# A change to a kernel

A Trainium2 kernel in raw Bass. Each change is traced through the code before it is run; then its result is given, and at the end why.

## The inputs

From the reference program:

~~~python
D_MODEL = 1024
BATCH = 1
SEQ = 1024
DEPTH = 2
MEM_LEN = 256
A_HEADS = 8
A_HEAD_DIM = 64
IDX_HEADS = 4
IDX_DIM = 64
TOPK_MAX = 256
B_HEADS = 4
B_QK_DIM = 64
B_V_DIM = 2 * B_QK_DIM
MIX_WIDTH = A_HEADS * A_HEAD_DIM + B_HEADS * B_V_DIM
MEM_HEADS = 4
MEM_HEAD_DIM = D_MODEL // MEM_HEADS
D_FF = 2816
CONV_WIDTH = 3
ROPE_THETA = 500000.0
ROPE_FRACTION = 4
Q_BLOCK = 128
EPS = 1e-6
SPLITS = (A_HEADS * A_HEAD_DIM, A_HEAD_DIM, A_HEAD_DIM,
          IDX_HEADS * IDX_DIM, IDX_DIM, IDX_HEADS,
          2 * B_HEADS * B_QK_DIM, 2 * B_HEADS * B_QK_DIM, B_HEADS * B_V_DIM)
IN_WIDTH = sum(SPLITS)
kernel_name = 'hybrid_dsa_diffattn_convglu_trunk'
_drawn_inputs = setup_inputs
def setup_inputs(seed: int = 0) -> dict:
    key = jax.random.key(seed)
    ks = jax.random.split(key, 24)
    f32 = jnp.float32
    def nrm(k, shape, scale):
        return jax.random.normal(k, shape, f32) * scale
    def gain(k, shape):
        return 1.0 + 0.02 * jax.random.normal(k, shape, f32)
    offset = jax.random.randint(ks[2], (BATCH, 1), 0, 1024, dtype=jnp.int32)
    positions = offset + jnp.arange(SEQ, dtype=jnp.int32)[None, :]
    return {
        'x': nrm(ks[0], (BATCH, SEQ, D_MODEL), 1.0),
        'mem': nrm(ks[1], (BATCH, MEM_LEN, D_MODEL), 1.0),
        'positions': positions,
        'mix_norm_g': gain(ks[3], (DEPTH, D_MODEL)),
        'w_in': nrm(ks[4], (DEPTH, D_MODEL, IN_WIDTH), D_MODEL ** -0.5),
        'lambda_q1': nrm(ks[5], (DEPTH, B_QK_DIM), 0.1),
        'lambda_k1': nrm(ks[6], (DEPTH, B_QK_DIM), 0.1),
        'lambda_q2': nrm(ks[7], (DEPTH, B_QK_DIM), 0.1),
        'lambda_k2': nrm(ks[8], (DEPTH, B_QK_DIM), 0.1),
        'diff_norm_g': gain(ks[9], (DEPTH, B_V_DIM)),
        'w_out': nrm(ks[10], (DEPTH, MIX_WIDTH, D_MODEL), MIX_WIDTH ** -0.5),
        'mem_attn_norm_g': gain(ks[11], (DEPTH, D_MODEL)),
        'mem_norm_g': gain(ks[12], (DEPTH, D_MODEL)),
        'w_q_mem': nrm(ks[13], (DEPTH, D_MODEL, D_MODEL), D_MODEL ** -0.5),
        'w_kv_mem': nrm(ks[14], (DEPTH, D_MODEL, 2 * D_MODEL), D_MODEL ** -0.5),
        'w_o_mem': nrm(ks[15], (DEPTH, D_MODEL, D_MODEL), D_MODEL ** -0.5),
        'ffn_norm_g': gain(ks[16], (DEPTH, D_MODEL)),
        'w_gate_up': nrm(ks[17], (DEPTH, D_MODEL, 2 * D_FF), D_MODEL ** -0.5),
        'conv_w': nrm(ks[18], (DEPTH, CONV_WIDTH, D_FF), CONV_WIDTH ** -0.5),
        'conv_b': nrm(ks[19], (DEPTH, D_FF), 0.02),
        'w_down': nrm(ks[20], (DEPTH, D_FF, D_MODEL), D_FF ** -0.5),
        'final_norm_g': gain(ks[21], (D_MODEL,)),
    }
def setup_inputs(seed=0):
    import zlib
    import numpy as np
    out = dict(_drawn_inputs(seed))
    spreads = {}
    factors = {'diff_norm_g': 3.555,
     'mem_attn_norm_g': 8.0,
     'mem_norm_g': 8.0,
     'ffn_norm_g': 3.036,
     'conv_b': 4.238,
     'final_norm_g': 2.742}
    for name, (base, spread) in spreads.items():
        noise = np.random.default_rng([zlib.crc32(name.encode()), seed]).standard_normal(out[name].shape)
        drawn = base * np.exp(spread * noise) if base else spread * noise
        out[name] = __import__('jax').numpy.asarray(drawn.astype(out[name].dtype))
    for name, factor in factors.items():
        out[name] = (out[name] * factor).astype(out[name].dtype)
    return out
~~~

## The kernel

This version passes the check below. Parts that the changes do not touch are left out, as marked.

~~~python
from contextlib import ExitStack
import math
import numpy as np
import concourse.bass as bass
from concourse import mybir
DEPTH, T, D, MEM, F = 2, 1024, 1024, 256, 2816
P = 128
KC = D // P
NB = T // P
HALF = 512
A_HEADS, DH, I_HEADS, B_HEADS = 8, 64, 4, 4
TOPK = 256
EPS = 1e-6
NEG = -1.0e30
FG = [6, 6, 5, 5]
NF = F // P
SEL = [qb for qb in range(NB) if (qb + 1) * P > TOPK]
SO = [P * qb * (qb + 1) // 2 for qb in range(NB)]
SC_W = P * NB * (NB + 1) // 2
C_QA, C_KA, C_QI, C_KI = 0, 512, 640, 896
C_QB, C_KB, C_VB = 964, 1476, 1988
IN_W = 2500
G_MIX, G_MQ, G_MK, G_FF, G_DIFF = 0, 8, 16, 24, 32
G_CB, G_CW, G_LAM = 33, 33 + NF, 33 + 4 * NF
G_W = G_LAM + 4 * DH
# ... lines 26 to 41 left out
UNITS = weight_units()
U_AT = {(k, i): n for n, (k, i, _, _) in enumerate(UNITS)}
F0 = [sum(FG[:g]) for g in range(len(FG))]
def rotary_tile(n):
    kinds = [u[0] for u in UNITS[:n + 1]]
    return sum(k in ROTARY for k in kinds) - 1 if kinds[-1] in ROTARY else None
ROTARY = ("ki", "qi", "ka", "qb", "kb", "qa")
N_PROJ = U_AT["qa", 3] + 1
I_AFTER = U_AT["vb", 0]
P2 = list(range(I_AFTER + 1, N_PROJ))
ROUNDS = {n: 2 if UNITS[n][0] == "vb" else 1 for n in P2}
LEFT = 32 - sum(ROUNDS.values())
B_ROUNDS = {(h, qb): int((h * NB + qb + 1) * LEFT / 32) - int((h * NB + qb) * LEFT / 32) for h in range(B_HEADS) for qb in range(NB)}
def b_events():
    ev = []
    late = []
    for u in range(B_HEADS * NB):
        h, qb = divmod(u, NB)
        ev += [("S", h, qb, 0), ("S", h, qb, 1)] + late
        late = []
        if u:
            ph, pq = divmod(u - 1, NB)
            ev.append(("T", ph, pq))
            if pq % 4 == 3:
                late = [("V", ph, pq // 4)]
    h = B_HEADS - 1
    return ev + [("T", h, NB - 1), ("V", h, 1)]
def a_units():
    return [(qb, g) for qb in range(NB) for g in range(2)]
def layer_jobs():
    j = [("ssq", 0)]
    for n in range(N_PROJ):
        j.append(("unit", n))
        j += {"qi": [("TW",)] if UNITS[n][1] == 0 else [], "ka": [("TVA",)], "vb": [("TVB", UNITS[n][1])]}.get(UNITS[n][0], [])
        if n == I_AFTER:
            j += [("I", qb, h) for qb in SEL for h in range(I_HEADS)]
    j += b_events() + [("DSS",)] + [("DB", h) for h in range(B_HEADS)]
    for ev in a_events():
        j += {"S": [("SA", *ev[1:], i) for i in range(4)], "T": a_transposes(*ev[1:]), "V": [("VA", *ev[1:])]}[ev[0]]
    o = U_AT["out", 0]
    j += [("unit", o + m) for m in range(5)] + [("TM0", 0), ("TM0", 1)] + [("unit", o + m) for m in range(5, KC)]
    km = U_AT["km", 0]
    j += [("unit", km), ("unit", km + 1), ("ssq", 1)] + [("unit", km + m) for m in range(2, 16)] + [("TVM", 0), ("TVM", 1)]
    j += [("unit", U_AT["qm", m]) for m in range(KC)]
    j += [("SM", 0, 0), ("SM", 0, 1)]
    for h in range(4):
        if h < 3:
            j += [("SM", h + 1, 0), ("SM", h + 1, 1)]
        j += [("TM", h, 0), ("TM", h, 1), ("VM", h, 0), ("VM", h, 1)]
    j += [("unit", U_AT["om", m]) for m in range(KC)] + [("ssq", 2)]
    j += [("unit", n) for n in range(U_AT["gate", 0], len(UNITS))]
    return j
def a_events():
    un = a_units()
    ev = []
    for v in range(len(un) + 2):
        if v < len(un):
            ev.append(("S",) + un[v])
        if v >= 2:
            ev.append(("V",) + un[v - 2])
        if 1 <= v <= len(un):
            ev.append(("T",) + un[v - 1])
    return ev
def a_transposes(qb, g):
    return [("TA", qb, g, k) for k in range(0, qb + 1, 2)]
JOBS = layer_jobs()
J = {name: n for n, name in enumerate(JOBS)}
assert len(J) == len(JOBS)
SETS = 4
BY_VEC, BY_ACT = SEL[:3], SEL[3:]
TAB_STEPS = 13
def program(nc, x, mem, pos, cols, gfin, w_in, w_out, w_q, w_kv, w_o, w_gu, w_dn, ident_in, vecs_in, cmask_in, h_spill, qk_spill, v_spill, out):
    f32, f32r, i32, u32, u8 = (mybir.dt.float32, mybir.dt.float32r, mybir.dt.int32, mybir.dt.uint32, mybir.dt.uint8)
    ALU, ACT, AX = mybir.AluOpType, mybir.ActivationFunctionType, mybir.AxisListType
    ctx = ExitStack()
    with ctx:
        base = (nc.sbuf_base + 63) // 64 * 64
        def at(name, shape, dt, off):
            return nc.alloc_sbuf_tensor_at(name, shape, dt, offset=base + off)
        KB = 1024
        XH, XL, RING, TAB, HB, AB = 0, 32 * KB, 64 * KB, 88 * KB, 96 * KB, 128 * KB
        AB_W = 18464
        CONST = AB + AB_W * 4
# ... lines 125 to 138 left out
        q_idx = at("q_idx", [P, 4, T], f32r, HB)
        k_idx = at("k_idx", [P, 2, T], f32r, HB + 16 * KB)
        relu_b = at("relu_b", [P, 2, T], f32, HB + 24 * KB)
        stack_at = [HB, XL]
        q_b = [at(f"q_b{s}", [P, 2, T], f32r, stack_at[s]) for s in range(2)]
        k_b = [at(f"k_b{s}", [P, 2, 2, T], f32r, stack_at[s] + 8 * KB) for s in range(2)]
        v_b = [at(f"v_b{s}", [P, T], f32, HB + 24 * KB + 4 * KB * s) for s in range(2)]
        out_b = at("out_b", [P, B_HEADS, T], f32, XH)
        pt_b = at("pt_b", [P, NB, HALF], f32, XH + 16 * KB)
        off = [0]
        def ab(name, shape, dt=f32, start=None):
            if start is not None:
                off[0] = start
            w = int(np.prod(shape[1:]))
            t = at(name, shape, dt, AB + off[0] * 4)
            off[0] += w
            assert off[0] <= AB_W, (name, off[0])
            return t
        score = ab("score", [P, SC_W], start=0)
        va = ab("va", [P, NB, DH])
        wi = ab("wi", [P, NB, I_HEADS])
        xb_at = off[0]
        xbuf = ab("xbuf", [P, 3, T])
        qa_at = off[0]
        q_a = ab("q_a", [P, A_HEADS, T], f32r)
        k_a = ab("k_a", [P, 2, T], f32r)
        rot = ab("rot", [P, T], start=qa_at)
        swp = ab("swp", [P, T])
        vf = ab("vf", [P, T])
        rt = ab("rt", [P, T])
        t_hi = ab("t_hi", [P, T], f32r)
        t_lo = ab("t_lo", [P, T], f32r)
        vt = ab("vt", [P, T])
        tie = ab("tie", [P, T], start=xb_at)
        rank = ab("rank", [P, T])
        d_sq = ab("d_sq", [P, T])
# ... lines 175 to 202 left out
        def cst(name, shape, dt=f32):
            t = at(name, shape, dt, coff[0])
            coff[0] += (int(np.prod(shape[1:])) * (1 if dt == u8 else 4) + 31) // 32 * 32
            return t
        ident_r, cmask_r = cst("ident_r", [P, P], f32r), cst("cmask_r", [P, P], f32r)
        ident, cmask = ident_r[:, :].bitcast(f32), cmask_r[:, :].bitcast(f32)
# ... lines 209 to 216 left out
        lam_s, lam_e, lam = cst("lam_s", [P, 2]), cst("lam_e", [P, 2]), cst("lam", [P, 1])
# ... lines 218 to 225 left out
        mxb, nbb, smb, rcb = (cst(n, [P, 2, 2]) for n in ("mxb", "nbb", "smb", "rcb"))
# ... lines 227 to 231 left out
        ps = [ctx.enter_context(nc.psum_tensor(f"ps{s}", [P, T], f32)) for s in range(SETS)]
        sems = {}
        def sem(name):
            sems[name] = ctx.enter_context(nc.semaphore(name))
            return sems[name]
# ... lines 237 to 256 left out
        def bank(job):
            return ps[J[job] % SETS]
        def wait_full(eng, job):
            eng.wait_ge(full[J[job] % SETS], J[job] // SETS + 1)
        def wait_drained(eng, job):
            eng.wait_ge(drained[J[job] % SETS], J[job] // SETS + 1)
        def full_of(job):
            return full[J[job] % SETS]
        def drained_of(job):
            return drained[J[job] % SETS]
        def rotary_rows(n):
            return slice(0, DH) if UNITS[n][0] in ("ki", "ka") else slice(0, P)
        def dsq(h):
            return (tie, d_sq)[h % 2][:, :]
        block = ctx.enter_context(nc.Block())
        LAST = JOBS[-1]
        @block.sync
        def _(sp):
            for tb in range(NB):
                sp.dma_start(tok_in[:, tb, :], x[0, tb * P:(tb + 1) * P, :]).then_inc(in_dma, 16)
            sp.wait_ge(layer_end, 4)
            for s in per_layer:
# ... lines 279 to 310 left out
        def _(pool):
            def split_lo(n):
                s, (_, _, kc, c) = n % 2, UNITS[n]
                pool.wait_ge(hi_done, n + 1)
                if n >= 2:
                    wait_full(pool, ("unit", n - 2))
                w = kc * c
                nc.gpsimd.tensor_tensor(w_lo[s][:, 0:w], raw[s][:, 0:w], w_hi[s][:, 0:w].bitcast(f32), ALU.subtract).then_inc(lo_done, 1)
            def rope(n, rows):
                r = rotary_tile(n)
                wait_drained(pool, ("unit", n))
                nc.gpsimd.tensor_tensor(swp[rows, :], swp[rows, :], sin_t[rows, :], ALU.mult).then_inc(pool_step, 1)
                pool.wait_ge(pool_step, r + 1)
                if r:
                    pool.wait_ge(qlo_done, r)
                nc.gpsimd.tensor_tensor(rt[rows, :], rot[rows, :], swp[rows, :], ALU.add).then_inc(rope_done, 1)
# ... lines 327 to 339 left out
        def _(act):
            A = nc.scalar.activation
            def split_hi(n):
                if n >= len(UNITS):
                    return
                s, (_, _, kc, c) = n % 2, UNITS[n]
                act.wait_ge(w_dma[s], 16 * (n // 2 + 1))
                if n >= 2:
                    wait_full(act, ("unit", n - 2))
                A(w_hi[s][:, 0:kc * c], raw[s][:, 0:kc * c], ACT.Copy).then_inc(hi_done, 1)
            def square(i, k):
                if k >= 3:
                    act.wait_ge(acc_done, 7 * i + k - 2)
                if k == 0 and i:
                    act.wait_ge(acc_done, 7 * i)
                    wait_full(act, ("ssq", i - 1))
                A(acc[:, :] if k == 0 else sq[:, k % 2, :], h_t[:, k, :], ACT.Square).then_inc(sq_done, 1)
            def root(job):
                wait_full(act, job)
                A(rstd[:, :], bank(job)[:, :], ACT.Sqrt, scale=1.0 / D, bias=eps[:, 0:1]).then_inc(drained_of(job), 1)
            def evacuate_t(h, qb):
                job, c = ("T", h, qb), qb % 4
                wait_full(act, job)
                if c == 0 and (h or qb):
                    wait_full(act, ("V", h, 0) if qb else ("V", h - 1, 1))
                A(pt_b[:, 0:qb + 1, c * P:(c + 1) * P], bank(job)[:, 0:(qb + 1) * P].rearrange("p (k q) -> p k q", q=P),
                  ACT.Copy).then_inc(drained_of(job), 1)
            rounds = [0]
            def count_above():
                r = rounds[0] = rounds[0] + 1
                act.wait_ge(above_done, r)
                a = 0
                for b, qb in enumerate(BY_ACT):
                    w = (qb + 1) * P
                    A(above[:, a:a + w], above[:, a:a + w], ACT.Copy,
                      accum_out=cnt_act[:, b:b + 1]).then_inc(count_done, 1)
                    a += w
# ... lines 377 to 393 left out
            with act.Fori(0, DEPTH) as L:
# ... lines 395 to 409 left out
                def spill_parts(n):
                    r, rows = rotary_tile(n), rotary_rows(n)
                    act.wait_ge(rope_done, r + 1)
                    if r:
                        act.wait_ge(hi_out, 16 * r)
                    A(t_hi[rows, :], rt[rows, :], ACT.Copy).then_inc(qhi_done, 1)
                    act.wait_ge(qhi_done, r + 1)
                    act.dma_start(qk_spill[r, 0, rows, :], t_hi[rows, :].bitcast(f32)).then_inc(hi_out, 16)
                    act.wait_ge(qlo_done, r + 1)
                    act.dma_start(qk_spill[r, 1, rows, :], t_lo[rows, :].bitcast(f32)).then_inc(lo_out, 16)
                def load_queries(dst, r, done):
                    for part in range(2):
                        act.dma_start(dst[DH * part:DH * part + DH, :, :].bitcast(f32),
                                      qk_spill[r, part, :, :].rearrange("(c r) t -> r c t", r=DH)).then_inc(done, 16)
                def load_keys(dst, r, part, heads, done):
                    src = qk_spill[r, part, 0:DH * heads, :].rearrange("(c r) t -> r c t", r=DH)
                    for half in range(2):
                        act.dma_start(dst[DH * half:DH * half + DH].bitcast(f32), src).then_inc(done, 16)
                def load_head(h):
                    s, rq, rk = h % 2, rotary_tile(U_AT["qb", h]), rotary_tile(U_AT["kb", h])
                    act.wait_ge(hi_out, 16 * (rk + 1))
                    act.wait_ge(lo_out, 16 * (rk + 1))
                    act.wait_ge(v_out, 16 * (h + 1))
                    load_queries(q_b[s], rq, stack_dma[s])
                    for part in range(2):
                        load_keys(k_b[s][:, part, :, :], rk, part, 2, stack_dma[s])
                    act.dma_start(v_b[s][:, :], v_spill[h, :, :]).then_inc(stack_dma[s], 16)
                for n in range(N_PROJ):
# ... lines 438 to 441 left out
                    if kind == "qi" and i == 0:
                        wait_full(act, ("TW",))
                        A(wi[:, :, :].rearrange("p t h -> p (t h)"), bank(("TW",))[:, 0:NB * I_HEADS], ACT.Copy).then_inc(drained_of(("TW",)), 1)
                    if kind == "ka":
                        wait_full(act, ("TVA",))
                        A(va[:, :, :].rearrange("p t d -> p (t d)"), bank(("TVA",))[:, 0:NB * DH], ACT.Copy).then_inc(drained_of(("TVA",)), 1)
                    if n == I_AFTER:
                        act.wait_ge(lo_out, 16 * 3)
# ... lines 450 to 454 left out
                    if kind == "vb":
                        job = ("unit", n)
                        wait_full(act, job)
                        A(vf[:, :], bank(job)[:, :], ACT.Copy).then_inc(drained_of(job), 1)
                        job = ("TVB", i)
                        wait_full(act, job)
                        if i:
                            act.wait_ge(v_out, 16 * i)
                        A(vt[:, :], bank(job)[:, :], ACT.Copy).then_inc(drained_of(job), 1)
                        wait_drained(act, job)
                        act.dma_start(v_spill[i, :, :], vt[:, :]).then_inc(v_out, 16)
                    if n == I_AFTER:
                        c = 0
                        for qb in SEL:
                            w = (qb + 1) * P
                            for h in range(I_HEADS):
                                job = ("I", qb, h)
                                wait_full(act, job)
                                if c >= 2:
                                    act.wait_ge(idx_done, c - 1)
                                A(relu_b[:, c % 2, 0:w], bank(job)[:, 0:w], ACT.Relu, scale=DH ** -0.5 * I_HEADS ** -0.5).then_inc(drained_of(job), 1)
                                c += 1
                    if kind == "vb" and i == 1:
                        act.wait_ge(idx_done, len(SEL) * I_HEADS)
                        load_head(0)
                    for _ in range(ROUNDS.get(n, 0)):
                        count_above()
                spill_parts(N_PROJ - 1)
                wait_full(act, ("unit", N_PROJ - 1))
                load_head(1)
                rk = rotary_tile(U_AT["ka", 0])
                act.wait_ge(hi_out, 16 * 16)
                act.wait_ge(lo_out, 16 * 16)
                for t in range(4):
                    load_queries(q_a[:, 2 * t:2 * t + 2, :], rotary_tile(U_AT["qa", t]), qa_dma)
                for part in range(2):
                    load_keys(k_a[:, part:part + 1, :], rk, part, 1, qa_dma)
                for ev in b_events():
                    if ev[0] == "S" and ev[3] == 1:
                        h, qb = ev[1], ev[2]
                        u, n = h * NB + qb, (qb + 1) * P
                        if qb == 2 and 1 <= h < B_HEADS - 1:
                            load_head(h + 1)
                        act.wait_ge(nb_ready, u + 1)
                        if u >= 2:
                            act.wait_ge(ab_ready, u - 1)
                        A(xbuf[:, (2 * u) % 3, 0:n], bank(("S", h, qb, 0))[:, 0:n], ACT.Exp, scale=DH ** -0.5,
                          bias=nbb[:, u % 2, 0:1], accum_out=smb[:, u % 2, 0:1]).then_inc(drained_of(("S", h, qb, 0)), 1)
                    elif ev[0] == "T":
                        evacuate_t(ev[1], ev[2])
                    elif ev[0] == "V":
                        h, c = ev[1], ev[2]
                        wait_full(act, ev)
                        A(out_b[:, h, c * HALF:(c + 1) * HALF], bank(ev)[:, 0:HALF], ACT.Copy).then_inc(drained_of(ev), 1)
                    if ev[0] == "T" or ev == ("S", 0, 0, 1):
                        u = ev[1] * NB + ev[2] + 1 if ev[0] == "T" else 0
                        if u == B_HEADS * NB:
                            continue
                        h, qb = divmod(u, NB)
                        n = (qb + 1) * P
                        A(xbuf[:, (2 * u + 1) % 3, 0:n], bank(("S", h, qb, 1))[:, 0:n], ACT.Exp, scale=DH ** -0.5,
                          bias=nbb[:, u % 2, 1:2], accum_out=smb[:, u % 2, 1:2]).then_inc(drained_of(("S", h, qb, 1)), 1)
                        for _ in range(B_ROUNDS[h, qb]):
                            count_above()
                wait_drained(act, ("V", B_HEADS - 1, 1))
                for h in range(B_HEADS):
                    if h >= 2:
                        act.wait_ge(dss_part, h - 1)
                    A(dsq(h), out_b[:, h, :], ACT.Square).then_inc(dsq_done, 1)
                wait_full(act, ("DSS",))
                A(rank[:, :], bank(("DSS",))[:, :], ACT.Sqrt, scale=1.0 / P, bias=eps[:, 0:1]).then_inc(drained_of(("DSS",)), 1)
                units = a_units()
                for ev in a_events():
                    _, qb, g = ev
                    v, n = units.index((qb, g)), (qb + 1) * P
                    if ev[0] == "S":
                        for i in range(4):
                            act.wait_ge(nba_ready, 4 * v + i + 1)
                            A(p_a[:, g, i, 0:n], p_a[:, g, i, 0:n], ACT.Exp, scale=DH ** -0.5, bias=nba[:, v % 2, i:i + 1],
                              accum_out=sma[:, v % 2, i:i + 1]).then_inc(exa_done, 1)
                    elif ev[0] == "T":
                        for job in a_transposes(qb, g):
                            k = job[3]
                            nk = min(2, qb + 1 - k)
                            wait_full(act, job)
                            A(pt_a[:, g, k:k + nk, :].rearrange("p k q -> p (k q)"), bank(job)[:, 0:nk * HALF], ACT.Copy).then_inc(drained_of(job), 1)
                    else:
                        job = ("VA", qb, g)
                        wait_full(act, job)
                        rows = slice(DH * g, DH * g + DH)
                        A(mixed[rows, 0:4, qb * P:(qb + 1) * P], bank(job)[rows, 0:HALF].rearrange("p (t q) -> p t q", q=P), ACT.Copy).then_inc(drained_of(job), 1)
                wait_drained(act, ("VA",) + units[-1])
                act.dma_start(mem_tok[:, :, :], mem[0, :, :].rearrange("(b p) d -> p b d", p=P)).then_inc(mem_dma, 16)
# ... lines 548 to 555 left out
                for m in range(KC):
                    split_hi(o + m + 1)
                    if m == 3:
                        act.wait_ge(mem_dma, 16)
                        for b in range(2):
                            A(sq[:, b, :], mem_tok[:, b, :], ACT.Square, accum_out=ssm[:, b:b + 1]).then_inc(ms_done, 1)
                        act.wait_ge(ms_done, 2)
                        A(sdm[:, :], ssm[:, :], ACT.Sqrt, scale=1.0 / D, bias=eps[:, 0:1]).then_inc(ms_done, 1)
                    if m == 5:
                        for b in range(2):
# ... lines 566 to 573 left out
                def mem_feat(n):
                    job, (kind, m, _, _) = ("unit", n), UNITS[n]
                    wait_full(act, job)
                    A((km_t if kind == "km" else vmf)[:, m, :], bank(job)[:, 0:MEM], ACT.Copy).then_inc(drained_of(job), 1)
                for n in range(km0, km0 + 2):
                    split_hi(n + 1)
# ... lines 580 to 587 left out
                for b in range(2):
                    job = ("TVM", b)
                    wait_full(act, job)
                    A(vm[:, b, :], bank(job)[:, :], ACT.Copy).then_inc(drained_of(job), 1)
                for m in range(KC):
                    n = U_AT["qm", m]
# ... lines 594 to 596 left out
                def mem_exps(h):
                    for c in range(2):
                        job = ("SM", h, c)
                        act.wait_ge(nbm_ready, 2 * h + c + 1)
                        if c == 0 and h:
                            wait_full(act, ("TM", h - 1, 1))
                        for i in range(4):
                            ins = A(pm[:, 4 * c + i, :], bank(job)[:, i * MEM:(i + 1) * MEM], ACT.Exp, scale=1.0 / 16.0,
                                    bias=nbm[:, c, i:i + 1], accum_out=smm[:, c, i:i + 1])
                        ins.then_inc(drained_of(job), 1)
# ... lines 607 to 662 left out
        def _(dve):
            V = nc.vector
            step = [0]
            def link(ins):
                step[0] += 1
                ins.then_inc(dve_step, 1)
                dve.wait_ge(dve_step, step[0])
            def mark(ins):
                step[0] += 1
                ins.then_inc(dve_step, 1)
                return step[0]
            def add_square(i, k):
                dve.wait_ge(sq_done, KC * i + k + 1)
                if k > 1:
                    dve.wait_ge(acc_done, 7 * i + k - 1)
                V.tensor_tensor(acc[:, :], acc[:, :], sq[:, k % 2, :], ALU.add).then_inc(acc_done, 1)
# ... lines 679 to 681 left out
                def low(k):
                    dve.wait_ge(xhi_done, low_at[0] + k + 1)
                    V.tensor_tensor(xs_lo[:, k, :], yb[:, k % 2, :], xs_hi[:, k, :].bitcast(f32), ALU.subtract).then_inc(xlo_done, 1)
# ... lines 685 to 691 left out
            def rope(n):
                job, rows, r = ("unit", n), rotary_rows(n), rotary_tile(n)
                wait_full(dve, job)
                if r:
                    dve.wait_ge(rope_done, r)
                mask = [p ^ 8 if p < 16 else p for p in range(32)]
                V.stream_shuffle(swp[rows, :], bank(job)[rows, :], mask)
                V.tensor_tensor(rot[rows, :], bank(job)[rows, :], cos_t[rows, :], ALU.mult).then_inc(drained_of(job), 1)
            def low_part(n):
                r, rows = rotary_tile(n), rotary_rows(n)
                dve.wait_ge(qhi_done, r + 1)
                if r:
                    dve.wait_ge(lo_out, 16 * r)
                V.tensor_tensor(t_lo[rows, :], rt[rows, :], t_hi[rows, :].bitcast(f32), ALU.subtract).then_inc(qlo_done, 1)
# ... lines 706 to 717 left out
            def tab(ins):
                tw[0] += 1
                ins.then_inc(tab_step, 1)
                dve.wait_ge(tab_step, tw[0])
# ... lines 722 to 741 left out
            with dve.Fori(0, DEPTH) as L:
# ... lines 743 to 757 left out
                def key_flip():
                    dve.wait_ge(dve_step, at["key"])
                    at["flip"] = mark(V.tensor_scalar(flip[:, :], cand[:, :], 31, 0x7FFFFFFF, ALU.arith_shift_right, ALU.bitwise_and))
                def key_to_float():
                    dve.wait_ge(dve_step, at["flip"])
                    at["thr"] = mark(V.scalar_tensor_tensor(thr_i[:, :], cand[:, :], -1, flip[:, :], ALU.bitwise_xor, ALU.bitwise_xor))
                def compare():
                    dve.wait_ge(dve_step, at["thr"])
                    dve.wait_ge(count_done, len(BY_ACT) * (31 - at["bit"]))
                    a = 0
                    for b, qb in enumerate(BY_ACT, len(BY_VEC)):
                        w = (qb + 1) * P
                        ins = V.tensor_scalar(above[:, a:a + w], score[:, SO[qb]:SO[qb] + w], thr[:, b:b + 1], None, ALU.is_ge)
                        a += w
                    ins.then_inc(above_done, 1)
                def count(b):
                    qb = BY_VEC[b]
                    w = (qb + 1) * P
                    if "count" in at:
                        dve.wait_ge(dve_step, at["count"][-2])
                    m = mark(V.tensor_scalar(junk[:, b % 2, 0:w], score[:, SO[qb]:SO[qb] + w], thr[:, b:b + 1], None, ALU.is_ge,
                                             ALU.add, accum_out=cnt[:, b:b + 1]))
                    at["count"] = at.get("count", [m])[-1:] + [m]
                def drop():
                    bit, nv = at["bit"], len(BY_VEC)
                    dve.wait_ge(dve_step, at["count"][-1])
                    mark(V.tensor_scalar(rej[:, 0:nv], cnt[:, 0:nv], float(TOPK), float(2 ** bit), ALU.is_lt, ALU.mult))
                    dve.wait_ge(count_done, len(BY_ACT) * (32 - bit))
                    at["rej"] = mark(V.tensor_scalar(rej[:, nv:], cnt_act[:, :], float(TOPK), float(2 ** bit), ALU.is_lt, ALU.mult))
                def next_key():
                    nxt = 1 << (at["bit"] - 1) if at["bit"] else 0
                    dve.wait_ge(dve_step, at["rej"])
                    at["key"] = mark(V.scalar_tensor_tensor(cand[:, :], rej[:, :].bitcast(i32), nxt, cand[:, :], ALU.bitwise_xor, ALU.bitwise_xor))
                    at["bit"] -= 1
                def search_round():
                    key_flip()
                    key_to_float()
                    compare()
                    for b in range(len(BY_VEC)):
                        count(b)
                    drop()
                    next_key()
# ... lines 800 to 841 left out
                    key_to_float()
                    compare()
                    if rotary_tile(n) is not None:
                        rope(n)
                    for b in range(len(BY_VEC)):
                        count(b)
                    drop()
                    next_key()
                low_part(N_PROJ - 1)
                for u in range(B_HEADS * NB):
                    h, qb = divmod(u, NB)
                    n, searching = (qb + 1) * P, B_ROUNDS[h, qb]
                    if searching:
                        key_flip()
                    for c in range(2):
                        job = ("S", h, qb, c)
                        wait_full(dve, job)
                        m = mark(V.reduce_max(mxb[:, u % 2, c:c + 1], bank(job)[:, 0:n], AX.X))
                        if searching and c == 0:
                            key_to_float()
                    if searching:
                        compare()
                    dve.wait_ge(dve_step, m)
                    V.tensor_scalar(nbb[:, u % 2, :], mxb[:, u % 2, :], -DH ** -0.5, None, ALU.mult).then_inc(nb_ready, 1)
                    if searching:
                        for b in range(len(BY_VEC)):
                            count(b)
                    wait_drained(dve, ("S", h, qb, 0))
                    wait_drained(dve, ("S", h, qb, 1))
                    r = rcb[:, u % 2, :]
                    m = mark(V.reciprocal(r, smb[:, u % 2, :]))
                    if searching:
                        drop()
                    dve.wait_ge(dve_step, m)
                    m = mark(V.tensor_tensor(r[:, 1:2], r[:, 1:2], lam[:, :], ALU.mult))
                    if searching:
                        next_key()
                    dve.wait_ge(dve_step, m)
                    e0, e1 = xbuf[:, (2 * u) % 3, 0:n], xbuf[:, (2 * u + 1) % 3, 0:n]
                    link(V.tensor_scalar(e1, e1, r[:, 1:2], None, ALU.mult))
                    V.scalar_tensor_tensor(e0, e0, r[:, 0:1], e1, ALU.mult, ALU.subtract).then_inc(ab_ready, 1)
                assert at["bit"] == -1
                key_flip()
                key_to_float()
                dve.wait_ge(dve_step, at["thr"])
                wait_drained(dve, ("DSS",))
                V.reciprocal(rank[:, :], rank[:, :]).then_inc(rsm_done, 1)
                for h in range(B_HEADS):
                    job = ("DB", h)
                    wait_full(dve, job)
                    V.scalar_tensor_tensor(mixed[:, 4 + h, :], out_b[:, h, :], g_diff[:, 0:1], bank(job)[:, :], ALU.mult,
                                           ALU.mult).then_inc(drained_of(job), 1)
                def selection(b):
                    qb = SEL[b]
                    n = (qb + 1) * P
                    flag = above
                    s, t = score[:, SO[qb]:SO[qb] + n], thr[:, b:b + 1]
                    mark(V.tensor_scalar(tie[:, 0:n], s, t, None, ALU.is_equal))
                    link(V.tensor_scalar(flag[:, 0:n], s, t, None, ALU.is_gt, ALU.add, accum_out=cnt[:, b:b + 1]))
                    link(V.tensor_scalar(ties_ok[:, b:b + 1], cnt[:, b:b + 1], -1.0, float(TOPK), ALU.mult, ALU.add))
                    link(V.tensor_tensor_scan(rank[:, 0:n], tie[:, 0:n], tie[:, 0:n], 0.0, ALU.add, ALU.max))
                    link(V.scalar_tensor_tensor(rank[:, 0:n], rank[:, 0:n], ties_ok[:, b:b + 1], tie[:, 0:n], ALU.is_gt, ALU.mult))
                    link(V.scalar_tensor_tensor(s, s, t, rank[:, 0:n], ALU.is_lt, ALU.add))
                    link(V.tensor_scalar(s, s, NEG, None, ALU.mult))
                units = a_units()
                def normalise(v, i):
                    qb, g = units[v]
                    n = (qb + 1) * P
                    dve.wait_ge(exa_done, 4 * v + i + 1)
                    link(V.reciprocal(rca[:, v % 2, i:i + 1], sma[:, v % 2, i:i + 1]))
                    V.tensor_scalar(p_a[:, g, i, 0:n], p_a[:, g, i, 0:n], rca[:, v % 2, i:i + 1], None, ALU.mult).then_inc(pa_ready, 1)
                prev = None
                for v, (qb, g) in enumerate(units):
# ... lines 915 to 917 left out
                    if v == 0:
                        dve.wait_ge(dve_step, step[0])
                    if v >= 2:
                        wait_full(dve, a_transposes(*units[v - 2])[-1])
                    for i in range(4):
                        job = ("SA", qb, g, i)
                        wait_full(dve, job)
                        V.tensor_tensor_reduce(out=p_a[:, g, i, 0:n], in0=bank(job)[:, 0:n], in1=score[:, SO[qb]:SO[qb] + n],
                                               scale=1.0, scalar=-3.0e38, op0=ALU.add, op1=ALU.max,
                                               accum_out=mxa[:, v % 2, i:i + 1]).then_inc(drained_of(job), 1)
                        if prev:
                            normalise(*prev)
                        wait_drained(dve, job)
                        V.tensor_scalar(nba[:, v % 2, i:i + 1], mxa[:, v % 2, i:i + 1], -DH ** -0.5, None, ALU.mult).then_inc(nba_ready, 1)
                        prev = (v, i)
                normalise(*prev)
                for k in range(KC):
                    dve.wait_ge(xhi_done, KC + k + 1)
                    V.tensor_tensor(xs_lo[:, k, :], mixed[:, k, :], xs_hi[:, k, :].bitcast(f32), ALU.subtract).then_inc(xlo_done, 1)
                def residual(n, m):
                    job = ("unit", n)
                    wait_full(dve, job)
                    V.tensor_tensor(h_t[:, m, :], h_t[:, m, :], bank(job)[:, :], ALU.add).then_inc(drained_of(job), 1)
                o = U_AT["out", 0]
                for m in range(KC):
# ... lines 943 to 949 left out
                    if m == 4:
                        for b in range(2):
                            job = ("TM0", b)
                            wait_full(dve, job)
                            V.tensor_tensor(yb[:, b, :].rearrange("p (k t) -> p k t", t=P), bank(job)[:, :].rearrange("p (k t) -> p k t", t=P),
                                            pack[:, G_MK:G_MK + KC].unsqueeze(2).to_broadcast([P, KC, P]), ALU.mult).then_inc(drained_of(job), 1)
                        for b in range(2):
                            dve.wait_ge(memh_done, b + 1)
# ... lines 958 to 963 left out
                def mem_max(h):
                    for c in range(2):
                        job = ("SM", h, c)
                        wait_full(dve, job)
                        link(V.reduce_max(mxm[:, c, :], bank(job)[:, :].rearrange("p (q k) -> p q k", k=MEM), AX.X))
                        V.tensor_scalar(nbm[:, c, :], mxm[:, c, :], -1.0 / 16.0, None, ALU.mult).then_inc(nbm_ready, 1)
# ... lines 970 to 1024 left out
        def _(pe):
            M = nc.tensor.matmul
            def claim(job):
                j = J[job]
                if j >= SETS:
                    pe.wait_ge(drained[j % SETS], j // SETS)
                return ps[j % SETS]
# ... lines 1032 to 1046 left out
            def sum_squares(dst, src, rows=slice(0, P)):
                for a in (0, HALF):
                    ins = M(dst[rows, a:a + HALF], ones[:, rows], src[:, a:a + HALF], start=True, stop=True)
                return ins
            def ssq(i):
                job = ("ssq", i)
                dst = claim(job)
                pe.wait_ge(acc_done, 7 * (i + 1))
                sum_squares(dst, acc).then_inc(full_of(job), 1)
            def scores(dst, q, k_hi, k_lo, n, last=True):
                for a in range(0, n, HALF):
                    b = min(a + HALF, n)
                    M(dst[:, a:b], q, k_hi[:, a:b], start=True, stop=False)
                    ins = M(dst[:, a:b], q, k_lo[:, a:b], start=False, stop=last or b < n)
                return ins
# ... lines 1062 to 1072 left out
            with pe.Fori(0, DEPTH) as L:
# ... lines 1074 to 1107 left out
                for ev in b_events():
# ... lines 1109 to 1112 left out
                        if qb == 0 and c == 0:
                            pe.wait_ge(stack_dma[s], 16 * 7 * (h // 2 + 1))
                        scores(dst, q_b[s][:, c, qb * P:(qb + 1) * P], k_b[s][:, 0, c, :], k_b[s][:, 1, c, :], n, last=False)
                        M(dst[:, n - P:n], ident_r[:, :], cmask_r[:, :], start=False, stop=True).then_inc(full_of(ev), 1)
                    elif ev[0] == "T":
                        _, h, qb = ev
                        u = h * NB + qb
                        pe.wait_ge(ab_ready, u + 1)
                        for k in range(qb + 1):
                            ins = nc.tensor.transpose(dst[:, k * P:(k + 1) * P], xbuf[:, (2 * u) % 3, k * P:(k + 1) * P], ident)
                        ins.then_inc(full_of(ev), 1)
                    elif ev[0] == "V":
                        _, h, c = ev
                        last = 4 * c + 3
                        wait_drained(pe, ("T", h, last))
                        for k in range(last + 1):
                            a = max(k - 4 * c, 0) * P
                            ins = M(dst[:, a:HALF], v_b[h % 2][:, k * P:(k + 1) * P], pt_b[:, k, a:HALF],
                                    start=(k == 0), stop=(k == last))
# ... lines 1132 to 1134 left out
                for h in range(B_HEADS):
                    pe.wait_ge(dsq_done, h + 1)
                    ins = sum_squares(dst, dsq(h), slice(32 * h, 32 * h + 32))
                    ins.then_inc(dss_part if h + 1 < B_HEADS else full_of(job), 1)
                pe.wait_ge(rsm_done, 1)
                for h in range(B_HEADS):
# ... lines 1141 to 1145 left out
                    ins.then_inc(full_of(job), 1)
                pe.wait_ge(qa_dma, 16 * 12)
                units = a_units()
                for ev in a_events():
# ... lines 1150 to 1174 left out
                for m in range(KC):
                    if m == 5:
                        for b in range(2):
# ... lines 1178 to 1182 left out
                            ins.then_inc(full_of(job), 1)
                    project(o + m, ready=(lambda k: pe.wait_ge(xlo_done, KC + k + 1)) if m == 0 else None)
                pe.wait_ge(meml_done, 2)
                km0 = U_AT["km", 0]
# ... lines 1187 to 1203 left out
                def mem_scores(h):
                    for d in range(2):
                        wait_drained(pe, ("unit", U_AT["qm", 2 * h + d]))
                    for c in range(2):
                        job = ("SM", h, c)
                        dst = claim(job)
                        for i in range(4):
                            qb = 4 * c + i
                            for d in range(2):
                                ins = M(dst[:, i * MEM:(i + 1) * MEM], qm[:, 2 * h + d, qb * P:(qb + 1) * P], km_t[:, 2 * h + d, :],
                                        start=(d == 0), stop=(d == 1))
                        ins.then_inc(full_of(job), 1)
# ... lines 1216 to 1261 left out
def kernel(x, mem, positions, mix_norm_g, w_in, lambda_q1, lambda_k1, lambda_q2, lambda_k2, diff_norm_g, w_out,
# ... lines 1263 to 1266 left out
    def fm(v):
        v = np.asarray(v)
        return np.swapaxes(v.reshape(v.shape[:-1] + (-1, P)), -1, -2)
    def rep(v):
        v = np.asarray(v)
        return np.repeat(v[:, None, :], P, axis=1)
# ... lines 1273 to 1280 left out
    ident = np.eye(P, dtype=np.float32)
# ... lines 1282 to 1289 left out
    args = [nc.dram_tensor(k, a.shape, mybir.dt.from_np(a.dtype), kind="ExternalInput").ap() for k, a in arrays.items()]
    spill = nc.dram_tensor("h_spill", (KC, P, T), mybir.dt.float32, kind="Internal").ap()
    qk_spill = nc.dram_tensor("qk_spill", (16, 2, P, T), mybir.dt.float32, kind="Internal").ap()
    v_spill = nc.dram_tensor("v_spill", (B_HEADS, P, T), mybir.dt.float32, kind="Internal").ap()
    out = nc.dram_tensor("out", (1, T, D), mybir.dt.float32, kind="ExternalOutput").ap()
# ... lines 1295 to 1298 left out
~~~

## The check

Each version is built for the chip and then run in the instruction-level simulator with its race detector on. The run must end, and the outputs must be finite and agree with the reference within bounds. A version can fail by a data race, a semaphore race, a deadlock, NaN or inf, wrong values, a read of memory that it has not written, or a refusal by the build. The simulator fills memory that was never written with NaN and refuses most reads of bytes that still belong to an earlier tile.

## Change 1, to the kernel above

~~~diff
--- before.py
+++ after.py
@@ -55,17 +55,18 @@
 def b_events():
     ev = []
     late = []
-    for u in range(B_HEADS * NB):
-        h, qb = divmod(u, NB)
-        ev += [("S", h, qb, 0), ("S", h, qb, 1)] + late
+    for u in range(B_HEADS * NB + 2):
+        if u < B_HEADS * NB:
+            h, qb = divmod(u, NB)
+            ev += [("S", h, qb, 0), ("S", h, qb, 1)]
+        ev += late
         late = []
-        if u:
-            ph, pq = divmod(u - 1, NB)
+        if u >= 2:
+            ph, pq = divmod(u - 2, NB)
             ev.append(("T", ph, pq))
             if pq % 4 == 3:
                 late = [("V", ph, pq // 4)]
-    h = B_HEADS - 1
-    return ev + [("T", h, NB - 1), ("V", h, 1)]
+    return ev + late
 def a_units():
     return [(qb, g) for qb in range(NB) for g in range(2)]
 def layer_jobs():
@@ -145,6 +146,7 @@
         v_b = [at(f"v_b{s}", [P, T], f32, HB + 24 * KB + 4 * KB * s) for s in range(2)]
         out_b = at("out_b", [P, B_HEADS, T], f32, XH)
         pt_b = at("pt_b", [P, NB, HALF], f32, XH + 16 * KB)
+        xmore = at("xmore", [P, 2, T], f32, XL + 24 * KB)
         off = [0]
         def ab(name, shape, dt=f32, start=None):
             if start is not None:
@@ -162,6 +164,7 @@
         qa_at = off[0]
         q_a = ab("q_a", [P, A_HEADS, T], f32r)
         k_a = ab("k_a", [P, 2, T], f32r)
+        xlast = ab("xlast", [P, T], start=qa_at + 7 * T)
         rot = ab("rot", [P, T], start=qa_at)
         swp = ab("swp", [P, T])
         vf = ab("vf", [P, T])
@@ -266,6 +269,9 @@
             return drained[J[job] % SETS]
         def rotary_rows(n):
             return slice(0, DH) if UNITS[n][0] in ("ki", "ka") else slice(0, P)
+        def exps(i):
+            i %= 6
+            return xbuf[:, i, :] if i < 3 else xmore[:, i - 3, :] if i < 5 else xlast[:, :]
         def dsq(h):
             return (tie, d_sq)[h % 2][:, :]
         block = ctx.enter_context(nc.Block())
@@ -485,7 +491,7 @@
                 rk = rotary_tile(U_AT["ka", 0])
                 act.wait_ge(hi_out, 16 * 16)
                 act.wait_ge(lo_out, 16 * 16)
-                for t in range(4):
+                for t in range(3):
                     load_queries(q_a[:, 2 * t:2 * t + 2, :], rotary_tile(U_AT["qa", t]), qa_dma)
                 for part in range(2):
                     load_keys(k_a[:, part:part + 1, :], rk, part, 1, qa_dma)
@@ -493,29 +499,22 @@
                     if ev[0] == "S" and ev[3] == 1:
                         h, qb = ev[1], ev[2]
                         u, n = h * NB + qb, (qb + 1) * P
-                        if qb == 2 and 1 <= h < B_HEADS - 1:
+                        if qb == 3 and 1 <= h < B_HEADS - 1:
                             load_head(h + 1)
                         act.wait_ge(nb_ready, u + 1)
-                        if u >= 2:
-                            act.wait_ge(ab_ready, u - 1)
-                        A(xbuf[:, (2 * u) % 3, 0:n], bank(("S", h, qb, 0))[:, 0:n], ACT.Exp, scale=DH ** -0.5,
-                          bias=nbb[:, u % 2, 0:1], accum_out=smb[:, u % 2, 0:1]).then_inc(drained_of(("S", h, qb, 0)), 1)
+                        for c in range(2):
+                            A(exps(2 * u + c)[:, 0:n], bank(("S", h, qb, c))[:, 0:n], ACT.Exp, scale=DH ** -0.5,
+                              bias=nbb[:, u % 2, c:c + 1], accum_out=smb[:, u % 2, c:c + 1]).then_inc(drained_of(("S", h, qb, c)), 1)
                     elif ev[0] == "T":
                         evacuate_t(ev[1], ev[2])
                     elif ev[0] == "V":
                         h, c = ev[1], ev[2]
                         wait_full(act, ev)
                         A(out_b[:, h, c * HALF:(c + 1) * HALF], bank(ev)[:, 0:HALF], ACT.Copy).then_inc(drained_of(ev), 1)
-                    if ev[0] == "T" or ev == ("S", 0, 0, 1):
-                        u = ev[1] * NB + ev[2] + 1 if ev[0] == "T" else 0
-                        if u == B_HEADS * NB:
-                            continue
-                        h, qb = divmod(u, NB)
-                        n = (qb + 1) * P
-                        A(xbuf[:, (2 * u + 1) % 3, 0:n], bank(("S", h, qb, 1))[:, 0:n], ACT.Exp, scale=DH ** -0.5,
-                          bias=nbb[:, u % 2, 1:2], accum_out=smb[:, u % 2, 1:2]).then_inc(drained_of(("S", h, qb, 1)), 1)
+                    if ev[0] == "S" and ev[3] == 1:
                         for _ in range(B_ROUNDS[h, qb]):
                             count_above()
+                load_queries(q_a[:, 6:8, :], rotary_tile(U_AT["qa", 3]), qa_dma)
                 wait_drained(act, ("V", B_HEADS - 1, 1))
                 for h in range(B_HEADS):
                     if h >= 2:
@@ -848,38 +847,48 @@
                     drop()
                     next_key()
                 low_part(N_PROJ - 1)
-                for u in range(B_HEADS * NB):
+                for u in range(B_HEADS * NB + 1):
                     h, qb = divmod(u, NB)
-                    n, searching = (qb + 1) * P, B_ROUNDS[h, qb]
+                    n, searching = (qb + 1) * P, B_ROUNDS.get((h, qb))
                     if searching:
                         key_flip()
-                    for c in range(2):
-                        job = ("S", h, qb, c)
-                        wait_full(dve, job)
-                        m = mark(V.reduce_max(mxb[:, u % 2, c:c + 1], bank(job)[:, 0:n], AX.X))
-                        if searching and c == 0:
-                            key_to_float()
-                    if searching:
-                        compare()
-                    dve.wait_ge(dve_step, m)
-                    V.tensor_scalar(nbb[:, u % 2, :], mxb[:, u % 2, :], -DH ** -0.5, None, ALU.mult).then_inc(nb_ready, 1)
-                    if searching:
-                        for b in range(len(BY_VEC)):
+                    if u < B_HEADS * NB:
+                        for c in range(2):
+                            job = ("S", h, qb, c)
+                            wait_full(dve, job)
+                            m = mark(V.reduce_max(mxb[:, u % 2, c:c + 1], bank(job)[:, 0:n], AX.X))
+                            if searching and c == 0:
+                                key_to_float()
+                        if searching:
+                            compare()
+                        dve.wait_ge(dve_step, m)
+                        V.tensor_scalar(nbb[:, u % 2, :], mxb[:, u % 2, :], -DH ** -0.5, None, ALU.mult).then_inc(nb_ready, 1)
+                    if u:
+                        ph, pq = divmod(u - 1, NB)
+                        w = (pq + 1) * P
+                        wait_drained(dve, ("S", ph, pq, 0))
+                        wait_drained(dve, ("S", ph, pq, 1))
+                        r = rcb[:, (u - 1) % 2, :]
+                        m = mark(V.reciprocal(r, smb[:, (u - 1) % 2, :]))
+                        if searching:
+                            count(0)
+                        dve.wait_ge(dve_step, m)
+                        m = mark(V.tensor_tensor(r[:, 1:2], r[:, 1:2], lam[:, :], ALU.mult))
+                        if searching:
+                            count(1)
+                        dve.wait_ge(dve_step, m)
+                        e0, e1 = exps(2 * u - 2)[:, 0:w], exps(2 * u - 1)[:, 0:w]
+                        m = mark(V.tensor_scalar(e1, e1, r[:, 1:2], None, ALU.mult))
+                        if searching:
+                            count(2)
+                        dve.wait_ge(dve_step, m)
+                        V.scalar_tensor_tensor(e0, e0, r[:, 0:1], e1, ALU.mult, ALU.subtract).then_inc(ab_ready, 1)
+                    elif searching:
+                        for b in range(3):
                             count(b)
-                    wait_drained(dve, ("S", h, qb, 0))
-                    wait_drained(dve, ("S", h, qb, 1))
-                    r = rcb[:, u % 2, :]
-                    m = mark(V.reciprocal(r, smb[:, u % 2, :]))
                     if searching:
                         drop()
-                    dve.wait_ge(dve_step, m)
-                    m = mark(V.tensor_tensor(r[:, 1:2], r[:, 1:2], lam[:, :], ALU.mult))
-                    if searching:
                         next_key()
-                    dve.wait_ge(dve_step, m)
-                    e0, e1 = xbuf[:, (2 * u) % 3, 0:n], xbuf[:, (2 * u + 1) % 3, 0:n]
-                    link(V.tensor_scalar(e1, e1, r[:, 1:2], None, ALU.mult))
-                    V.scalar_tensor_tensor(e0, e0, r[:, 0:1], e1, ALU.mult, ALU.subtract).then_inc(ab_ready, 1)
                 assert at["bit"] == -1
                 key_flip()
                 key_to_float()
@@ -1119,7 +1128,7 @@
                         u = h * NB + qb
                         pe.wait_ge(ab_ready, u + 1)
                         for k in range(qb + 1):
-                            ins = nc.tensor.transpose(dst[:, k * P:(k + 1) * P], xbuf[:, (2 * u) % 3, k * P:(k + 1) * P], ident)
+                            ins = nc.tensor.transpose(dst[:, k * P:(k + 1) * P], exps(2 * u)[:, k * P:(k + 1) * P], ident)
                         ins.then_inc(full_of(ev), 1)
                     elif ev[0] == "V":
                         _, h, c = ev
~~~

### Trace

1. Hunks in order.
- `b_events`: T moves from one unit behind S to two. V stays one trip behind its T.
- New `xmore` [P,2,T] at `XL + 24 * KB`, and new `xlast` [P,T] at `qa_at + 7 * T`.
- `exps(i)`: a ring of six over `xbuf`, `xmore`, `xlast`.
- ACT: `q_a` loads cut from 4 to 3 and the fourth moved after the B events. `load_head` moves from qb 2 to qb 3. Both exps now sit at S, the `ab_ready` wait is gone, and `count_above` sits at S.
- DVE: the loop takes 33 trips, with unit u-1 normalised in trip u and counts interleaved.
- PE: the transpose reads `exps(2 * u)`.

2. Event list by hand.
- u=0: S0 S0. u=1: S1 S1. u=2: S2 S2 T0. u=5: S5 S5 T3, late=V(0,0). u=6: S6 S6 V(0,0) T4.
- u=31: S31 S31 T29. u=32: T30. u=33: T31, late=V(3,1), which `return ev + late` appends.
- All 64 S, 32 T and 8 V are present, so the job count and later bank parity are unchanged.

3. Space of the new names.
- `q_b[1]` takes 8 KiB at XL and `k_b[1]` takes 16 KiB at XL+8K, ending at XL+24K. `xmore` takes exactly XL+24K to XL+32K. Both `v_b` lie in HB.
- AB words: score ends at 4608, va at 5120, wi at 5152, xbuf at 8224, q_a at 16416, k_a at 18464 (= `AB_W`). `xlast` is 15392..16416, exactly `q_a[:, 7]`.
- `rot` restarts at `qa_at`, so the cursor is restored. `vt` ends at 15392 and does not overlap `xlast`.

4. Could something else live there during B?
- For `xlast`: the old code loaded all of `q_a` before B, so no B-live data could survive there. The ACT waits that preceded that load (`hi_out`, `lo_out`, `wait_full(act, ("unit", N_PROJ - 1))`) still precede the first `xlast` write at u=2.
- For `xmore`: the layout at lines 125 to 138 is left out. The names suggest that `xs_lo` fills XL. Its projection reads end before the same `wait_full`. Any further tenant is not visible, and none is assumed.

5. Ring reuse, since `act.wait_ge(ab_ready, u - 1)` went.
- Unit u writes slots 2u and 2u+1 mod 6, the slots of u-3: u=3 writes 0,1; u=30 writes 0,1; u=31 writes 2,3.
- The last reader of u-3's even slot is PE T(u-3), which waits `ab_ready` ≥ u-2. That count also covers DVE's reads of the odd slot.
- ACT meets T(u-3) at the end of event trip u-1, with `wait_full(act, job)`, before S(u,1). For u=3, T0 is evacuated in trip 2. The removed wait is replaced.

6. Two-deep small tiles.
- `smb[u%2]`: ACT writes after `nb_ready` u+1. DVE read unit u-2's value in trip u-1 and waited for that reciprocal's mark before trip u.
- `nbb[u%2]`: DVE overwrites in trip u. In trip u-1 it passed both `wait_drained` of unit u-2, so the old bias was consumed.
- `rcb[(u-1)%2]`: the previous reader is the final op of u-3. Trip u first waits for S(u) full, and PE issues S(u) after T(u-3), which waited for that op's `ab_ready`.
- Trip 32 has no S wait. Its prior reader, the final op of unit 29, ran in trip 30. Trip 31 then waited on marks of later VectorE instructions, and the Trainium skill gives that queue as strict FIFO. This closes.

7. VectorE read-after-write, which that skill's VectorE page warns is not safe by program order alone.
- reciprocal → wait m → lam multiply → wait m → e1 scale → wait m → final op. Each `m` is taken before the interleaved count, whose own mark does not replace it.
- `count(0)`, `(1)`, `(2)` keep their order, so `junk[b % 2]` keeps its waits. `drop` waits for the last count.
- At u=0 the `elif` would run all three if that unit searched. At u=32 `.get` gives None.

8. Deadlock in the search?
- In trip u, `drop` waits for ACT's count of unit u. ACT reaches it after the exps of u, which need `nb_ready` u+1, posted earlier in trip u. `compare` precedes it too.
- Before that ACT needs T(u-3), fed by trip u-2. No cycle results. Rounds per unit match on both sides.

9. Bank claims, four jobs back.
- S(u,0) needs T(u-4). S(u,1) needs S(u-1,0). T(u-2) needs S(u-1,1). All are drained by ACT without needing the claimant.
- With V inserted: V needs S(u-1,1), T(u-2) needs T(u-3), and the following T(u-1) needs V, which ACT drains before T(u-2).
- T(u-2) on PE waits `ab_ready` u-1 from trip u-1. T31 gets count 32 from trip 32. ACT reads S banks only after both maxima, so no PSUM collision appears.

10. Head reload.
- `load_head(h + 1)` overwrites the stack of h-1. T(h-1,7) comes at u=8h+1 and V(h-1,1) at 8h+2. ACT waits for that V before S(8h+3,1), where qb is 3.
- Keeping qb 2 would have been too early; the hunk moved it.
- `pt_b`: T(h,0) still waits for V(h-1,1), and T(h,4) for V(h,0). Both V precede those T.

11. Late `q_a[:, 6:8]` load.
- The last `xlast` use is i=59 (unit 29). ACT has passed T31 full, hence `ab_ready` 32, before issuing the DMA.
- The DMA count is 6 + 4 + 2 = 12, matching `16 * 12`. PE waits for the total, and ACT issues the load before DSS, so no cycle forms.

12. Later aliases and legality.
- `tie`, `rank` and `d_sq` sit on xbuf 0, 1, 2, last used by units 30, 30 and 31. ACT writes them after T31 and V(3,1).
- Transposes read slots 0, 2 and 4 (`xmore[1]`), written by Exp and DVE over 0:n, and PE reads only that width. All operands are ordinary f32 SBUF.

13. Weighing. No fault was found. The riskiest access is ACT rewriting a ring slot without `ab_ready`; the earlier `wait_full` in `evacuate_t` closes it. What remains open is an unseen tenant of XL+24K. The forecast is a pass.

Verdict before the run: it passes the check (chance of passing: 91 in 100).

### Result

The version passed the check.

## Why change 1 passed

A near version failed with a data race:

~~~text
RaceCondition: Single-core race (core 0)
WRITE(xbuf_81) without proper synchronization with prior op READ(xbuf_81) which is PE instruction #1173, but this WRITE is only synchronized with PE instructions through #1172.
Prior Instruction I-7347 :  PE Matmult wait:S[ab_ready]>=1 out=[dt.float32@ps1_set:[[1024, 128], [1, 128]]] in=[dt.float32@ident_r_120_set:[[128, 128], [1, 128]], dt.float32@xbuf_81_set:[[3072, 128], [1, 128]]] start_tensor_calc=True stop_tensor_calc=True is_transpose=True tile_size=(128, 128) tile_position=(0, 0)  update:S[full1]++1
[cut]
~~~

From that version to this one:

~~~diff
--- before.py
+++ after.py
@@ -165,4 +165,5 @@
         q_a = ab("q_a", [P, A_HEADS, T], f32r)
         k_a = ab("k_a", [P, 2, T], f32r)
+        xlast = ab("xlast", [P, T], start=qa_at + 7 * T)
         rot = ab("rot", [P, T], start=qa_at)
         swp = ab("swp", [P, T])
@@ -270,6 +271,6 @@
             return slice(0, DH) if UNITS[n][0] in ("ki", "ka") else slice(0, P)
         def exps(i):
-            i %= 5
-            return xbuf[:, i, :] if i < 3 else xmore[:, i - 3, :]
+            i %= 6
+            return xbuf[:, i, :] if i < 3 else xmore[:, i - 3, :] if i < 5 else xlast[:, :]
         def dsq(h):
             return (tie, d_sq)[h % 2][:, :]
@@ -491,5 +492,5 @@
                 act.wait_ge(hi_out, 16 * 16)
                 act.wait_ge(lo_out, 16 * 16)
-                for t in range(4):
+                for t in range(3):
                     load_queries(q_a[:, 2 * t:2 * t + 2, :], rotary_tile(U_AT["qa", t]), qa_dma)
                 for part in range(2):
@@ -514,4 +515,5 @@
                         for _ in range(B_ROUNDS[h, qb]):
                             count_above()
+                load_queries(q_a[:, 6:8, :], rotary_tile(U_AT["qa", 3]), qa_dma)
                 wait_drained(act, ("V", B_HEADS - 1, 1))
                 for h in range(B_HEADS):
~~~

The ring is where this could most easily have broken, because the change drops `act.wait_ge(ab_ready, u - 1)`. With `i %= 6`, unit u reuses the slots of unit u-3. Event trip u-1 ends with T(u-3), and `wait_full(act, job)` in `evacuate_t` holds ACT until that transpose is complete. ACT meets it before either exp of unit u. T(u-3) itself waited for `ab_ready`, so DVE's last reads of both slots are covered as well.

The near version had `i %= 5`. Unit 2's second exp is index 5, hence slot 0, still holding unit 0's result. ACT issues it at S(0,2,1), but T0 comes after that pair. The message fits: the reader waits `S[ab_ready]>=1`, so it is T0, PE #1173, while the write is ordered only through #1172. The writing instruction is cut, so unit 2's second exp is the likely one. `xlast` supplies the sixth slot.

In the kernel before the change, the ring of three was safe because the second exp followed T(u-1) and the first waited for `ab_ready`.

The deciding rule comes from code and message: a slot last read by another engine may be rewritten only after a wait covering that reader. The near version on a chip: not run.

The trace in hindsight. Step 5 decided it: slots of u-3, with T(u-3) evacuated in trip u-1; u=3 writes 0,1, u=30 writes 0,1 and u=31 writes 2,3, all recounted. Also recounted: `xlast` at 15392..16416, the six, four and two loads making 12, last `xlast` index 59, and the bank claims of step 9. Step 4 rested on left-out lines for tenants of XL+24K; the pass shows no conflict that the simulator detects there. Step 6 closes trip 32 partly by VectorE's FIFO order; the pass settles this for the simulator only.

To carry over. When a wait is dropped and a ring resized, list for each slot its last reader on every engine and find the wait the writer passes before rewriting it. Run the first reuse by hand for both writes of a unit, since an odd ring can put the second write one unit earlier.
